# A change to a kernel

A Trainium2 kernel in raw Bass. Each change is traced through the code before it is run; then its result is given, and at the end why.

## The inputs

From the reference program:

~~~python
D_MODEL = 1024
BATCH = 1
SEQ = 512
DEPTH = 2
CHUNK = 64
N_META = 16
HEAD_DIM = 64
N_Q_HEADS = D_MODEL // HEAD_DIM
N_KV_HEADS = N_Q_HEADS // 4
GROUP = N_Q_HEADS // N_KV_HEADS
WINDOW = 128
WINDOW_CHUNKS = WINDOW // CHUNK
CONV_CH = D_MODEL
CONV_K = 31
D_FF = ((8 * D_MODEL // 3 + 127) // 128) * 128
Q_W = N_Q_HEADS * HEAD_DIM
KV_W = N_KV_HEADS * HEAD_DIM
P_IN = 2 * CONV_CH + Q_W + 2 * KV_W + 2 * D_MODEL
EPS = 1e-6
NEG = -1e30
kernel_name = "hybrid_conformer_swa_sink_meta"
_drawn_inputs = setup_inputs
def setup_inputs(seed: int = 0) -> dict:
    key = jax.random.key(seed)
    ks = jax.random.split(key, 24)
    nrm = lambda k, shape, s: jax.random.normal(k, shape, jnp.float32) * s
    gain = lambda k, shape: 1.0 + nrm(k, shape, 0.05)
    return {
        "x": nrm(ks[0], (BATCH, SEQ, D_MODEL), 1.0),
        "meta_tokens": nrm(ks[1], (N_META, D_MODEL), 1.0),
        "ffn1_norm": gain(ks[2], (DEPTH, D_MODEL)),
        "ffn1_w_in": nrm(ks[3], (DEPTH, D_MODEL, 2 * D_FF), D_MODEL ** -0.5),
        "ffn1_w_out": nrm(ks[4], (DEPTH, D_FF, D_MODEL), D_FF ** -0.5),
        "mix_norm": gain(ks[5], (DEPTH, D_MODEL)),
        "w_in": nrm(ks[6], (DEPTH, D_MODEL, P_IN), D_MODEL ** -0.5),
        "gate_bias": nrm(ks[7], (DEPTH, 2 * D_MODEL), 0.02),
        "conv_w": nrm(ks[8], (DEPTH, CONV_K, CONV_CH), CONV_K ** -0.5),
        "conv_b": nrm(ks[9], (DEPTH, CONV_CH), 0.02),
        "conv_ln_g": gain(ks[10], (DEPTH, CONV_CH)),
        "conv_ln_b": nrm(ks[11], (DEPTH, CONV_CH), 0.02),
        "conv_w_out": nrm(ks[12], (DEPTH, CONV_CH, D_MODEL), CONV_CH ** -0.5),
        "q_norm": gain(ks[13], (DEPTH, HEAD_DIM)),
        "k_norm": gain(ks[14], (DEPTH, HEAD_DIM)),
        "attn_sinks": nrm(ks[15], (DEPTH, N_Q_HEADS), 0.5),
        "attn_w_out": nrm(ks[16], (DEPTH, Q_W, D_MODEL), Q_W ** -0.5),
        "w_out": nrm(ks[17], (DEPTH, D_MODEL, D_MODEL), D_MODEL ** -0.5),
        "ffn2_norm": gain(ks[18], (DEPTH, D_MODEL)),
        "ffn2_w_in": nrm(ks[19], (DEPTH, D_MODEL, 2 * D_FF), D_MODEL ** -0.5),
        "ffn2_w_out": nrm(ks[20], (DEPTH, D_FF, D_MODEL), D_FF ** -0.5),
    }
def setup_inputs(seed=0):
    import zlib
    import numpy as np
    out = dict(_drawn_inputs(seed))
    spreads = {}
    factors = {'gate_bias': 8.0,
     'conv_b': 3.191,
     'conv_ln_b': 6.589,
     'q_norm': 8.0,
     'k_norm': 8.0,
     'attn_sinks': 8.0}
    for name, (base, spread) in spreads.items():
        noise = np.random.default_rng([zlib.crc32(name.encode()), seed]).standard_normal(out[name].shape)
        drawn = base * np.exp(spread * noise) if base else spread * noise
        out[name] = __import__('jax').numpy.asarray(drawn.astype(out[name].dtype))
    for name, factor in factors.items():
        out[name] = (out[name] * factor).astype(out[name].dtype)
    return out
~~~

## The kernel

This version passes the check below. Parts that the changes do not touch are left out, as marked.

~~~python
from contextlib import ExitStack
import concourse.bass as bass
from concourse import mybir
F32, F32R = mybir.dt.float32, mybir.dt.float32r
ACT = mybir.ActivationFunctionType
ALU = mybir.AluOpType
AX = mybir.AxisListType
P = 128
DEPTH, D, SEQ, META = 2, 1024, 512, 16
CHUNK, HD, CONV_K = 64, 64, 31
FF = 2816
NT = META + SEQ
# ... lines 13 to 21 left out
NQ, NKV = D // HD, D // HD // 4
GROUPS = NKV
NCH = SEQ // CHUNK
PAD = CHUNK - META
WIN = 2 * CHUNK
# ... lines 27 to 50 left out
B_ATT = B_MIX + GROUPS * GB_N
# ... lines 52 to 61 left out
NPOS = 1 + NCH
SB = 3
NBAT = NPOS // SB
WK = WIN + META
# ... lines 66 to 83 left out
def tok0(pos):
    return 0 if pos == 0 else META + CHUNK * (pos - 1)
def npos(pos):
    return META if pos == 0 else CHUNK
# ... lines 88 to 172 left out
def build(nc, x, params, qk_gain, sinks, pairs, outs6, outs5, mixes, out):
    rows = lambda w: w.rearrange("l (k p) n -> p l k n", p=P)
    ctx = ExitStack()
    with ctx:
        def sb(name, shape, dt=F32, at=ctx):
            return at.enter_context(nc.sbuf_tensor(name, shape, dt))
        def sem(name):
            return ctx.enter_context(nc.semaphore(name))
# ... lines 181 to 202 left out
        sink = sb("sink", [P, DEPTH, GROUPS, 2])
        lsink = sb("lsink", [P, GROUPS, 2])
        qstd = sb("qstd", [P, NPOS, 2])
        qrms, nqrms = sb("qrms", [P, NPOS, 2]), sb("nqrms", [P, NPOS, 2])
# ... lines 207 to 209 left out
        eps1, eps64, halves = sb("eps1", [P, 1]), sb("eps64", [P, 1]), sb("halves", [P, 2])
# ... lines 211 to 236 left out
        qsq = pflat[:, 0:2 * NT].rearrange("p (n j) -> p n j", j=2)
        po = ctx.enter_context(nc.psum_tensor("po", [P, 4, 512], F32))
        pstat = ctx.enter_context(nc.psum_tensor("pstat", [P, 2, 512], F32))
        ptr = ctx.enter_context(nc.psum_tensor("ptr", [P, 512], F32))
        pov = ctx.enter_context(nc.psum_tensor("pov", [P, 512], F32))
        qss = pov[:, 0:2 * NPOS].rearrange("p (n h) -> p n h", h=2)
# ... lines 243 to 287 left out
                return ga[:, 0:KP, :].rearrange("p k n -> p (k n)")
            return tmp[:, :]
        def first_sq(m):
            return ga[:, KP + m % 4, :]
        def ps(n):
            return (n + 1) % 2
        def out_block(s, c, m):
            last = s * KF + CHUNKS[c][1] - 1
            a, b = BLOCKS[m % 2]
            return (s * len(CHUNKS) + c) * NB + m + 1, OUT_UNITS[1 - REGION[last]][m % 3], b - a
        def out_load(s, c, m):
            return (s * len(CHUNKS) + c) * len(range(m % 3, NB, 3)) + m // 3 + 1
        def mix_units(bufs, n):
            return units(bufs, MIX_UNITS[n % 4], 2)
        def mix_turn(l, n):
            return n % 4, (l * NBLK + n) // 4 + 1
        def x7_stage(s):
            return s
        def two(ap):
            return ap.rearrange("p (h n) -> p h n", h=2)
        def two1(ap):
            return ap.rearrange("p k (h n) -> p (k h) n", h=2)
        w_hi, w_neg = [sem(f"w_hi{s}") for s in range(4)], sem("w_neg")
        w_lo = [sem(f"w_lo{s}") for s in range(4)]
        raw_in, raw22_in = [sem(f"raw_in{s}") for s in range(2)], [sem(f"raw22_in{s}") for s in range(2)]
        prm_in, first_lo, sq_used = sem("prm_in"), sem("first_lo"), sem("sq_used")
        a_hi, a_neg, a_lo = sem("a_hi"), sem("a_neg"), [sem(f"a_lo{s}") for s in range(2)]
        a22_hi, a22_neg, a22_lo = sem("a22_hi"), sem("a22_neg"), [sem(f"a22_lo{s}") for s in range(2)]
        s_sum, s_hi, s_lo = sem("s_sum"), sem("s_hi"), sem("s_lo")
        ob_in, ob_hi, ob_lo = [sem(f"ob_in{s}") for s in range(3)], sem("ob_hi"), sem("ob_lo")
        b_done, t_step, x7_hi, x7_lo = sem("b_done"), sem("t_step"), sem("x7_hi"), sem("x7_lo")
        e1_done, e5_done, e6_done = sem("e1_done"), sem("e5_done"), sem("e6_done")
        c11_taken, c12_taken = sem("c11_taken"), sem("c12_taken")
        c22_taken, c21_taken = sem("c22_taken"), sem("c21_taken")
        gate_done, h_done = sem("gate_done"), sem("h_done")
        ffn_taken, res_done = sem("ffn_taken"), sem("res_done")
        blk_used = sem("blk_used")
        out_taken = sem("out_taken")
        x_in = [sem(f"x_in{k}") for k in range(KD)]
        par_in = sem("par_in")
        const_done, halves_done = sem("const_done"), sem("halves_done")
        gkq_done = sem("gkq_done")
        x_hi, x_sq, x_lo = sem("x_hi"), sem("x_sq"), sem("x_lo")
        acc_done = sem("acc_done")
        stat_ready, std_ready, rms_ready = sem("stat_ready"), sem("std_ready"), sem("rms_ready")
        silu_done = sem("silu_done")
# ... lines 334 to 340 stand in the diff
        tanh_done, u_ready = sem("tanh_done"), sem("u_ready")
        s_ready, mask_done, m_ready = sem("s_ready"), sem("mask_done"), sem("m_ready")
        max_step, neg_step = sem("max_step"), sem("neg_step")
        exp_done, p_ready = sem("exp_done"), sem("p_ready")
        tr_ready, pt_ready, pv_done = sem("tr_ready"), sem("pt_ready"), sem("pv_done")
        o_hi, o_lo = sem("o_hi"), sem("o_lo")
        conv_step = sem("conv_step")
        den_step, lay0 = sem("den_step"), sem("lay0")
        ln_acc, ln_mu, ln_d, ln_sq, ln_var = (sem(f"ln_{n}") for n in ("acc", "mu", "d", "sq", "var"))
        ln_std, ln_r, ln_y, ln_silu, ln_hi, ln_lo = (
            sem(f"ln_{n}") for n in ("std", "r", "y", "silu", "hi", "lo"))
        mg_sum, mg_hi, mg_lo = (sem(f"mg_{n}") for n in ("sum", "hi", "lo"))
        fin_out = sem("fin_out")
        block = ctx.enter_context(nc.Block())
        def tile(l, n):
            return l * NBLK + n
        def norm(l, which):
            return l * 3 + which
        def lead(l):
            return 1 if l == LAST else 0
        def place(l, g, pos):
            if l == LAST:
                return l * GROUPS * NPOS + g * (NPOS - 1) + pos - 1
            return (l * GROUPS + g) * NPOS + pos
        def o_from(l, b):
            return tok0(max(b * SB, lead(l)))
        def short(l, g, i):
            return l == LAST and (i < 2 or i > 2 and FILL[g][i - 3][0] in (GA, GB))
        @block.sync
        def _(sp):
            def load_x(k):
                sp.dma_start(resid[:, k, :], x[:, k, :]).then_inc(x_in[k], 16)
            def load_pair(j):
                j0, j1 = run_of(j)
                if j - 2 >= j0:
                    sp.wait_ge(a_hi, j - 1)
                    sp.wait_ge(s_sum, 4 * (j - 1))
                if j in (2, 3):
                    sp.wait_ge(first_lo, j)
                sp.dma_start(raw[:, j % 2, KP:4 * KP, :], pairs[j, :, KP:4 * KP, :]).then_inc(raw_in[j % 2], 16)
                if j - 2 >= j0:
                    sp.wait_ge(a22_hi, j - 1)
                sp.dma_start(raw[:, j % 2, 0:KP, :], pairs[j, :, 0:KP, :]).then_inc(raw22_in[j % 2], 16)
            def load_out(s, c, m):
                count, u, k = out_block(s, c, m)
                sp.wait_ge(blk_used, out_freed(s, c, m))
# ... lines 387 to 407 left out
            for l in range(DEPTH):
                stage(2 * l)
                for g in range(GROUPS):
                    sp.wait_ge(kn_ready, l * GROUPS + g + 1)
# ... lines 412 to 421 left out
        def _(pool):
            nc.gpsimd.memset(eps64[:, :], HD * EPS).then_inc(const_done, 1)
# ... lines 424 to 472 left out
        def _(act):
# ... lines 474 to 564 left out
            def std(l, which):
                act.wait_ge(*((stat_ready, norm(l, which)) if norm(l, which) else (sq_used, KD)))
                post = drops(l, which)
                func(cols(t0[:, :], post), bank(pstat, post), ACT.Sqrt, bias=eps1[:, :], scale=1.0 / D)\
# ... lines 569 to 645 left out
                                act.wait_ge(lay, l + 1)
                            if f == 0 and m in (5, 7):
                                neg(l, B_MIX + (m - 5) // 2)
                            act.wait_ge(res_done, (s * len(CHUNKS) + c) * KD + m + 1)
                            outer(l, m, 1 if f == 0 else 3, R_MIX if f == 0 else None)
            act.wait_ge(const_done, CONSTS)
            func(negm[:, 0, 0:1], eps1[:, :], ACT.Copy).then_inc(pt_ready, 1)
            act.wait_ge(prm_in, 16)
            for m in range(KD):
                act.wait_ge(x_in[m], 16)
                x7_parts(0, 0, 0, m, prm[:, m, R_FFN1 * DEPTH:R_FFN1 * DEPTH + 1])
                if m == 1:
                    base_hi(0)
                if m == 3:
                    base22_hi(0)
                if m == 5:
                    sum_hi(0, 0)
            sum_hi(0, 1)
            base_hi(1)
            def attn_exp(l, g, b, i):
                if b == 0 and i < lead(l):
                    return
                if i == (lead(l) if b == 0 else 0):
                    act.wait_ge(m_ready, (l * GROUPS + g) * NBAT + b + 1)
                for h in range(2):
                    scale, bias = qrms[:, b * SB + i, h:h + 1], negm[:, i, h:h + 1]
                    at = (2 * i + h) * WK
                    func(pw[:, (b + 1) % 2, at:at + WK], score(i, h),
                         ACT.Exp, scale=scale, bias=bias, accum_out=psum[:, i, h:h + 1])
                if i == SB - 1:
                    func(sexp[:, :, :], sdif[:, :, :], ACT.Exp).then_inc(exp_done, 1)
            def take_pt(l, g, pos):
                if pos < lead(l):
                    return
                n = place(l, g, pos)
                act.wait_ge(tr_ready, n + 1)
                act.wait_ge(pv_done, n + 1)
                if pos:
                    func(pt[:, :, :], ptr[:, 0:2 * P].rearrange("p (h n) -> p h n", h=2), ACT.Copy)
                func(ptm[:, :], ptr[0:MB, 2 * P:3 * P], ACT.Copy).then_inc(pt_ready, 1)
            def o_view(ap3, l, b):
                lo_, hi_ = o_from(l, b), tok0(b * SB + SB - 1) + CHUNK
                return ap3[:, :, lo_:hi_], pov[:, 0:384].rearrange("p (j n) -> p j n", j=2)[:, :, 0:hi_ - lo_]
            def take_o(l, g, b):
                act.wait_ge(pv_done, place(l, g, (b + 1) * SB) + 1)
                dst, src = o_view(ah[:, 2 * g:2 * g + 2, :], l, b)
# ... lines 692 to 703 stand in the diff
                    return
                act.wait_ge(out_taken, tile(l, T_MIX) + g * GB_N + i + 3)
                if kind == B:
                    func(t1[:, :], t1[:, :], ACT.Tanh, scale=0.5).then_inc(tanh_done, 1)
                else:
                    buf, row = (ga, R_GA) if kind == GA else (gb, R_GB)
                    a = first(l == LAST)
                    func(buf[:, j, a:], buf[:, j, a:], ACT.Tanh, scale=0.5,
                         bias=lp[:, j, row:row + 1])
            def square_q(l, g, j):
                act.wait_ge(out_taken, tile(l, T_MIX) + g * GB_N + j + 3)
                a = first(l == LAST)
                func(qsq[:, a:, j], qb[:, a:, j], ACT.Square).then_inc(qsq_ready, 1)
            for l in range(DEPTH):
                ffn(l, 0)
                for g in range(GROUPS):
                    def h(i):
                        neg(l, B_MIX + g * GB_N + i + 3)
                    spill = g > 0
                    if spill:
                        take_pt(l, g - 1, 6)
                        take_pt(l, g - 1, 7)
                    if g == 0:
                        std(l, 1)
                        neg(l, B_MIX + 2)
                    h(0)
                    if spill:
                        take_pt(l, g - 1, 8)
                    square_q(l, g, 0)
                    if spill:
                        take_o(l, g - 1, 2)
                    h(1)
                    square_q(l, g, 1)
                    h(2)
                    act.wait_ge(out_taken, tile(l, T_MIX) + g * GB_N + 2 + 3)
                    func(t0[0:HD, :], kvp[0:HD, PAD:], ACT.Square).then_inc(ksq_ready, 1)
                    h(3)
# ... lines 741 to 746 stand in the diff
                    for i in range(SB):
                        attn_exp(l, g, 0, i)
                    h(6)
                    fill_tanh(l, g, 6)
                    h(7)
                    take_pt(l, g, 0)
                    fill_tanh(l, g, 7)
                    attn_exp(l, g, 1, 0)
                    take_pt(l, g, 1)
                    attn_exp(l, g, 1, 1)
                    attn_exp(l, g, 1, 2)
                    h(8)
                    take_pt(l, g, 2)
                    fill_tanh(l, g, 8)
                    attn_exp(l, g, 2, 0)
                    attn_exp(l, g, 2, 1)
                    take_o(l, g, 0)
                    take_pt(l, g, 3)
                    attn_exp(l, g, 2, 2)
                    h(9)
                    take_pt(l, g, 4)
                    fill_tanh(l, g, 9)
                    take_pt(l, g, 5)
                    h(10)
                    take_o(l, g, 1)
                    fill_tanh(l, g, 10)
                g = GROUPS - 1
                for pos in (6, 7, 8):
                    take_pt(l, g, pos)
                take_o(l, g, 2)
                def block_hi(n):
                    neg(l, n + 1)
                block_hi(B_ATT + 2)
                block_hi(B_ATT + 3)
                post = l == LAST
                a = first(post)
                for k in range(KD):
                    act.wait_ge(ln_d, l * KD + k + 1)
                    act.wait_ge(ln_acc, l * LN_SUMS + KD - 1 + max(k - 1, 0))
                    func(sq_m[:, k % 2, a:], cv[:, k, a:], ACT.Square).then_inc(ln_sq, 1)
                    if k == 4:
                        block_hi(B_ATT + 4)
                block_hi(B_ATT + 5)
                act.wait_ge(ln_var, l + 1)
                func(cols(t0[:, :], post), bank(pstat, post), ACT.Sqrt, bias=eps1[:, :], scale=1.0 / D)\
                    .then_inc(ln_std, 1)
                block_hi(B_ATT + 6)
                for k in range(KD):
                    act.wait_ge(ln_y, l * KD + k + 1)
                    func(cv[:, k, a:], cv[:, k, a:], ACT.Silu, scale=lp[:, k, R_LG:R_LG + 1],
                         bias=lp[:, k, R_LB:R_LB + 1]).then_inc(ln_silu, 1)
# ... lines 798 to 823 left out
        def _(pe):
            mm, tr = nc.tensor.matmul, nc.tensor.transpose
            def products(l, n, out_slot, kt, mh_, ml_, begin=True, last=True, before=None, mid=None,
# ... lines 827 to 830 left out
                for k in range(k0, kt):
# ... lines 832 to 835 left out
                    for p, (w, v) in enumerate(((wh, mh_), (wh, ml_), (wl, mh_))):
                        for h, t, width in pieces(post):
                            ins = mm(po[:, 2 * out_slot + h, 0:width], w[:, k, :],
# ... lines 839 to 841 left out
                if done:
                    ins.then_inc(blk_used, 1)
            def seventh(name, j, bank, begin=True, ks=range(KP), before=None):
# ... lines 845 to 848 left out
                for kp in ks:
                    if before:
                        before(kp)
                    for p, (a, b) in enumerate(((hi, x7h), (hi, x7l), (lo, x7h))):
                        ins = mm(bank, a[:, kp, :], b[:, kp, cols7], start=begin and kp == 0 and p == 0,
                                 stop=kp == KP - 1 and p == 2, skip_group_check=True)
                if KP - 1 in ks:
                    ins.then_inc(blk_used, 1)
            def free(l, t):
                pe.wait_ge(out_taken, tile(l, t) + 1)
            def stat(l, which):
                acc = acc_m
                pe.wait_ge(acc_done, norm(l, which) * (KD + 2))
                for h, t, width in pieces(drops(l, which)):
                    ins = mm(pstat[:, h, 0:width], ones[:, :], acc[:, t:t + width], start=True, stop=True)
                ins.then_inc(stat_ready, 1)
            def first_stat(m):
                pe.wait_ge(x_sq, m + 1)
                for h, t, width in pieces(False):
                    ins = mm(pstat[:, h, 0:width], ones[:, :], first_sq(m)[:, t:t + width], start=m == 0,
                             stop=m == KD - 1, skip_group_check=True)
                ins.then_inc(sq_used, 1)
# ... lines 871 to 881 left out
            def out_products(s, c, b, ks):
# ... lines 883 to 887 left out
                for k in ks:
# ... lines 889 to 891 left out
                    for p, (w, v) in enumerate(((hi, hh), (hi, hl), (lo, hh))):
                        for h, x, width in pieces(post):
                            ins = mm(po[:, 2 * ps(m) + h, 0:width], w[:, k, :], v[:, t, x:x + width],
                                     start=t == 0 and p == 0, stop=t == CHUNK_T - 1 and p == 2,
                                     skip_group_check=True)
                if size - 1 in ks:
                    ins.then_inc(blk_used, 1)
# ... lines 899 to 929 left out
                            bank_free(7)
                            if j:
                                pe.wait_ge(c12_taken, j)
                            seventh("P5", j, Z, ks=early, before=x7(2))
                            late = range(KP - 1, KP)
                            seventh("P1", j, X, ks=late, before=tile_pair)
                            seventh("P2", j, Y, ks=late, before=x7(1))
                            seventh("P5", j, Z, ks=late, before=x7(2))
                            if s:
                                stat(l, which)
                        else:
                            seventh("P1", j, X)
                            pe.wait_ge(c11_taken, j)
                            seventh("P2", j, Y)
                            if j == j0:
                                bank_free(7)
                                pe.wait_ge(c12_taken, j)
                            else:
                                late_products(j - 1)
                            pe.wait_ge(s_lo, 2 * j + 1)
                            seventh("P5", j, Z)
                        pe.wait_ge(e1_done, j + 1)
                        seventh("P6", j, X, begin=False)
                        if j > j0:
                            last_product(j - 1)
                        pe.wait_ge(s_lo, 2 * j + 2)
                        pe.wait_ge(e5_done, j + 1)
                        seventh("P3", j, Z, begin=False)
                    before_b = (s * len(CHUNKS) + c) * NB
                    pe.wait_ge(ob_lo, before_b + 1)
                    pe.wait_ge(c21_taken, j1 - 1)
                    pe.wait_ge(h_lo, j1 - 2)
                    out_products(s, c, 0, range(1))
                    late_products(j1 - 1)
                    out_products(s, c, 0, range(1, 2))
                    last_product(j1 - 1)
                    for b in range(NB):
                        pe.wait_ge(ob_lo, before_b + b + 1)
                        m = b // 2
                        if m > 1 and b % 2 == 0:
                            pe.wait_ge(ffn_taken, before_c + m - 1)
                        out_products(s, c, b, range(0 if b else 2, out_block(s, c, b)[2]))
            pe.wait_ge(const_done, CONSTS)
            pe.wait_ge(halves_done, 4)
            tr(ptr[:, 0:P], ident[:, :], ident[:, :]).then_inc(blk_used, 2)
# ... lines 975 to 985 stand in the diff
                for c in range(NCH):
                    tr(ptr[:, c * HD:(c + 1) * HD], kvp[HD:P, c * CHUNK:c * CHUNK + WIN], ident[HD:P, HD:P])
# ... lines 988 to 993 stand in the diff
                    pe.wait_ge(kn_dup, 16 * (l * GROUPS + g + 1))
                else:
                    pe.wait_ge(exp_done, n)
                for i in range(lead(l) if b == 0 else 0, SB):
                    pos = b * SB + i
                    q = qb[:, tok0(pos):tok0(pos) + CHUNK, :].rearrange("p n j -> p (n j)")
                    rows_of = [slice(h * HD, (h + 1) * HD) for h in range(2)]
                    for h, r in enumerate(rows_of):
                        if pos:
                            c = (pos - 1) * WK + (1 - h) * META
                            ins = mm(score(i, h), q[r, :], kw[r, c:c + WK], start=True, stop=True)
                        else:
                            ins = mm(s_meta(i, h), q[r, :], kw[r, 0:META], start=True, stop=True)
                ins.then_inc(s_ready, 1)
            def turn(l, g, pos):
                if pos < lead(l):
                    return
                n = place(l, g, pos)
                b, i = pos // SB, pos % SB
                pe.wait_ge(p_ready, (l * GROUPS + g) * NBAT + b + 1)
                pe.wait_ge(pt_ready, n + 1)
                if pos:
                    for h in range(2):
                        at = (2 * i + h) * WK + h * META
                        tr(ptr[:, h * P:(h + 1) * P], pw[:, (b + 1) % 2, at:at + WIN], ident[:, :])
                at = 2 * i * WK + WIN
                tr(ptr[0:MB, 2 * P:3 * P], pw[:, (b + 1) % 2, at:at + MB], ident[:, :])\
                    .then_inc(tr_ready, 1)
            def mix_values(l, g, pos):
                if pos < lead(l):
                    return
                n = place(l, g, pos)
                b = pos // SB
                pe.wait_ge(pt_ready, n + 2)
                if pos == max(b * SB, lead(l)):
                    pe.wait_ge(o_lo, (l * GROUPS + g) * NBAT + b + 1)
                w, off = npos(pos), tok0(pos) - o_from(l, b)
                dst = pov[:, 0:384].rearrange("p (j n) -> p j n", j=2)[:, :, off:off + w]
                cut = lambda a: a.rearrange("p (n j) -> p j n", j=2)[:, :, 0:w]
                if pos:
                    for h in range(2):
                        mm(dst[h * HD:(h + 1) * HD], vw[:, pos - 1, :], cut(pt[:, h, :]), start=True,
                           stop=False, skip_group_check=True)
                mm(dst, vm[:, :], cut(ptm[:, :]), start=pos == 0, stop=True,
                   skip_group_check=True).then_inc(pv_done, 1)
            def mixer_in(l):
                for g in range(GROUPS):
                    T = lambda pos, gg=g: turn(l, gg, pos)
                    V = lambda pos, gg=g: mix_values(l, gg, pos)
                    S = lambda b, gg=g: scores(l, gg, b)
# ... lines 1044 to 1050 stand in the diff
                            9: do(lambda: V(3), lambda: T(4)), 10: do(lambda: V(5), lambda: T(6))}
                    if g:
                        mids[0] = do(lambda: V(6, before), lambda: T(7, before))
                        ends[0] = do(lambda: V(7, before), lambda: T(8, before))
                        mids[1] = do(lambda: V(8, before))
                    else:
                        mids[0] = do(lambda: stat(l, 1))
                    for i in range(GB_N):
                        n = g * GB_N + i
                        if n < 2:
                            pe.wait_ge(ffn_taken, (2 * l + 1) * len(CHUNKS) * KD - 1 + n)
                        free(l, T_MIX + n)
                        products(l, B_MIX + n, ps(n), KD, xh, xl, mid=mids.get(i),
                                 before=x_tile(l, 1) if n == 0 else None, post=short(l, g, i))
                        if i in ends:
                            ends[i]()
            def attn_out_start(l):
                g = GROUPS - 1
                V = lambda pos: mix_values(l, g, pos)
                T = lambda pos: turn(l, g, pos)
                for m in range(2):
                    free(l, T_ATT + m)
                    products(l, B_ATT + m, ps(m), KD - 2, ah, al, last=False, done=False, post=l == LAST,
                             mid=(lambda: (V(6), T(7))) if m == 0 else (lambda: V(8)))
                    if m == 0:
                        V(7)
                        T(8)
                pe.wait_ge(o_lo, (l + 1) * GROUPS * NBAT + 1)
                for m in range(2):
                    products(l, B_ATT + m, ps(m), KD, ah, al, begin=False, k0=KD - 2, post=l == LAST)
            for l in range(DEPTH):
                post = l == LAST
                ffn(l, 0)
                mixer_in(l)
                attn_out_start(l)
                def ln_sum(count, done):
                    pe.wait_ge(ln_acc, l * LN_SUMS + count)
                    for h, t, width in pieces(post):
                        ins = mm(pstat[:, h, 0:width], ones[:, :], acc_m[:, t:t + width],
                                 start=True, stop=True)
                    ins.then_inc(done, 1)
                ln_sum(KD - 1, ln_mu)
                for m in range(2, KD):
                    free(l, T_ATT + m)
                    products(l, B_ATT + m, ps(m), KD, ah, al, post=post,
                             mid=(lambda: ln_sum(LN_SUMS, ln_var)) if m == 4 else None)
# ... lines 1097 to 1106 left out
        def _(dve):
            tt, ts, stt = nc.vector.tensor_tensor, nc.vector.tensor_scalar, nc.vector.scalar_tensor_tensor
# ... lines 1109 to 1111 left out
            for h in range(2):
                for half in range(2):
                    nc.vector.memset(halves[h * HD:(h + 1) * HD, half:half + 1], float(h == half))\
# ... lines 1115 to 1117 left out
            def x_lo_part(l, which, m, s, gain):
                n = norm(l, which)
                dve.wait_ge(x_hi, l * KD + m + 1)
                stt(xl[:, m, :], resid[:, m, :], gain, xh[:, m, :].bitcast(F32), ALU.mult, ALU.subtract)\
# ... lines 1122 to 1127 left out
            def x7_operands(l, which, s, m):
# ... lines 1129 to 1143 left out
                stt(part(T2), part(T1), -1.0, part(B22), ALU.mult, ALU.subtract).then_inc(t_step, 1)
                dve.wait_ge(t_step, 4 * k + 3)
                stt(part(T4), part(T2), -1.0, part(B21), ALU.mult, ALU.subtract).then_inc(t_step, 1)
# ... lines 1147 to 1205 left out
            def layer_params(l):
                dve.wait_ge(x_sq, norm(l, 0) * KD + KD)
                dve.wait_ge(x7_lo, (2 * l + 1) * KD)
                if l == 0:
                    dve.wait_ge(prm_in, 16)
                    dve.wait_ge(par_in, 32)
                    tt(gkq[:, :], qk[:, 0:DEPTH], qk[:, DEPTH:], ALU.mult).then_inc(gkq_done, 1)
# ... lines 1213 to 1225 left out
                ts(lsink[:, :, :], lsink[:, :, :], -1.0, None, ALU.mult)
                ts(lp[:, :, R_GA:R_GB + 1], lp[:, :, R_GA:R_GB + 1], 0.5, None, ALU.mult).then_inc(lay, 1)
# ... lines 1228 to 1230 left out
            def rms_of(l, which):
                dve.wait_ge(std_ready, norm(l, which) + 1)
                t = first(drops(l, which))
                nc.vector.reciprocal(rms[:, t:], t0[:, t:]).then_inc(rms_ready, 1)
# ... lines 1235 to 1248 left out
            def gate_norm(j, h):
# ... lines 1250 to 1252 left out
                tt(g, g, rms[:, a + h * w:a + (h + 1) * w], ALU.mult).then_inc(gate_done, 1)
# ... lines 1254 to 1260 left out
            def inner(j):
# ... lines 1262 to 1265 left out
                tt(h[:, 0:w], x_bank(j), silu[:, 0:w], ALU.mult).then_inc(c21_taken, 1)
                dve.wait_ge(c22_taken, j + 1)
                tt(h[:, w:], h[:, w:], silu[:, w:], ALU.mult).then_inc(h_done, 1)
            def inner_lo(j):
# ... lines 1270 to 1272 left out
                stt(hl[:, i, a:a + 2 * w], scratch(j)[2], -1.0, hh[:, i, a:a + 2 * w].bitcast(F32), ALU.mult,
                    ALU.subtract).then_inc(h_lo, 1)
            def ffn(l, f):
                s = 2 * l + f
                post = s == STAGES - 1
                for c, (ta, tb) in enumerate(CHUNKS):
# ... lines 1279 to 1324 left out
                    for m in range(KD):
# ... lines 1326 to 1338 left out
                        stt(cols(t0[:, :], post), slot(ps(m), post), 0.5, cols(rms[:, :], post), ALU.mult, ALU.mult)\
# ... lines 1340 to 1347 left out
            def mixer_out(l):
# ... lines 1349 to 1351 left out
                for m in range(KD):
                    if m == 1:
                        sum12(j0)
                        sum43(j0)
                    if m in (2, 3):
                        sum_lo(j0, m - 2)
                    ready(l, B_MO + m)
                    stt(cols(resid[:, m, :], post), slot(ps(m), post), 0.5, cols(resid[:, m, :], post), ALU.mult,
                        ALU.add).then_inc(out_taken, 1)
                    x7_operands(l, 2, 2 * l + 1, m)
            def taps(l, begin, last):
                a = first(l == LAST)
                for j, k in ORDER[begin:last]:
                    u = ub[:, j % U_SLOTS, k + a:k + NT]
                    w = lp[:, j, R_CW + k:R_CW + k + 1]
                    if k == 0:
                        dve.wait_ge(u_ready, l * KD + j + 1)
                        ts(cv[:, j, a:], u, w, lp[:, j, R_CB:R_CB + 1], ALU.mult, ALU.add).then_inc(conv_step, 1)
                    else:
                        dve.wait_ge(conv_step, l * KD * CONV_K + STEP_OF[j, k - 1])
                        stt(cv[:, j, a:], u, w, cv[:, j, a:], ALU.mult, ALU.add).then_inc(conv_step, 1)
            def take(l, g, i):
                n = g * GB_N + i
                ready(l, B_MIX + n)
                if i < 2:
                    dst = qb[:, :, i]
                elif i == 2:
                    dst = kvp[:, PAD:]
                else:
                    kind, j = FILL[g][i - 3]
                    if kind == A:
                        if j >= U_SLOTS:
                            dve.wait_ge(conv_step, l * KD * CONV_K + STEP_OF[j - U_SLOTS, CONV_K - 1])
                        stt(two(ub[:, j % U_SLOTS, CONV_K - 1:]), slot(ps(n)), 0.5, two(rms[:, :]),
                            ALU.mult, ALU.mult).then_inc(out_taken, 1)
                        return
                    dst = t1[:, :] if kind == B else (ga if kind == GA else gb)[:, j, :]
                post = short(l, g, i)
                tt(cols(dst, post), slot(ps(n), post), cols(rms[:, :], post), ALU.mult).then_inc(out_taken, 1)
            def glu(l, g, i):
                if i < 3 or FILL[g][i - 3][0] != B:
                    return 0
                j = FILL[g][i - 3][1]
                dve.wait_ge(tanh_done, l * KD + j + 1)
                u = ub[:, j % U_SLOTS, CONV_K - 1:]
                stt(u, t1[:, :], 1.0, u, ALU.add, ALU.mult).then_inc(u_ready, 1)
                return 1
            windows = kw[0:HD, META:].rearrange("p (c n) -> p c n", n=WK)
            metas = kw[0:HD, :]
# ... lines 1401 to 1411 stand in the diff
                meta = lambda a: a[:, 0:META].rearrange("p (o n) -> p o n", o=1).to_broadcast([HD, NCH + 1, META])
                stt(metas, meta(k), lgkq[:, :], meta(r), ALU.mult, ALU.mult)
                chunks = lambda a, n: a[:, META:META + n * CHUNK].rearrange("p (c n) -> p c n", n=CHUNK)
                n1 = NCH - 1
# ... lines 1416 to 1421 stand in the diff
                dve.wait_ge(s_ready, n + 1)
                if b == 0:
                    for h in range(2):
                        if not lead(l):
                            nc.vector.memset(s_win(0, h), NEG)
                        nc.vector.memset(s_win(1, h)[:, 0:CHUNK], NEG).then_inc(mask_done, 1)
                    dve.wait_ge(mask_done, 2 * (l * GROUPS + g + 1))
                nc.vector.tensor_reduce(smax[:, :, :].rearrange("p i h -> p h i"), scr, AX.X,
                                        ALU.max).then_inc(max_step, 1)
                dve.wait_ge(max_step, n * MAX_STEPS + 1)
                tt(negm[:, :, :], smax[:, :, :], nqrms[:, b * SB:(b + 1) * SB, :], ALU.mult)\
                    .then_inc(max_step, 1)
                dve.wait_ge(max_step, n * MAX_STEPS + 2)
                ns = lsink[:, g:g + 1, :].to_broadcast([P, SB, 2])
                tt(negm[:, :, :], negm[:, :, :], ns, ALU.min).then_inc(neg_step, 1)
                dve.wait_ge(neg_step, n + 1)
                tt(sdif[:, :, :], negm[:, :, :], ns, ALU.subtract).then_inc(m_ready, 1)
            def norm_p(l, g, b):
                n = (l * GROUPS + g) * NBAT + b
                dve.wait_ge(exp_done, n + 1)
                tt(rden[:, :, :], psum[:, :, :], sexp[:, :, :], ALU.add).then_inc(den_step, 1)
                dve.wait_ge(den_step, DEN_STEPS * n + 1)
                nc.vector.reciprocal(rden[:, :, :], rden[:, :, :]).then_inc(den_step, 1)
                dve.wait_ge(den_step, DEN_STEPS * n + 2)
                w = pw[:, (b + 1) % 2, 0:NS].rearrange("p (t k) -> p t k", k=WK)
                rd = rden[:, :, :].rearrange("p i (h o) -> p (i h) o", o=1)
                r = 2 * lead(l) if b == 0 else 0
                tt(w[:, r:, :], w[:, r:, :], rd[:, r:, :].to_broadcast([P, 2 * SB - r, WK]), ALU.mult)\
                    .then_inc(p_ready, 1)
            def o_lo_part(l, g, b):
                dve.wait_ge(o_hi, (l * GROUPS + g) * NBAT + b + 1)
                a, z = o_from(l, b), tok0(b * SB + SB - 1) + CHUNK
                src = pov[:, 0:384].rearrange("p (j n) -> p j n", j=2)[:, :, 0:z - a]
                js = slice(2 * g, 2 * g + 2)
                tt(al[:, js, a:z], src, ah[:, js, a:z].bitcast(F32), ALU.subtract).then_inc(o_lo, 1)
            for l in range(DEPTH):
                ffn(l, 0)
                nc.vector.memset(ub[:, :, 0:CONV_K - 1], 0.0)
                nc.vector.memset(kvp[:, 0:PAD], 0.0)
                nc.vector.memset(kw[0:HD, META:META + CHUNK], 0.0)
                nc.vector.memset(vm[:, :], 0.0)
                rms_of(l, 1)
                dve.wait_ge(rms_ready, norm(l, 1) + 1)
                tap, inputs = 0, 0
                for g in range(GROUPS):
                    for i in range(GB_N):
                        if i == 9:
                            o_lo_part(l, g, 0)
                        take(l, g, i)
                        if i == 1 and g:
# ... lines 1472 to 1477 stand in the diff
                            norm_p(l, g, 0)
                        if i == 8:
                            norm_p(l, g, 1)
                            row_max(l, g, 2)
                        if i == 10:
                            o_lo_part(l, g, 1)
                        n = tap
                        while n < min(tap + TAPS[i], len(ORDER)) and ORDER[n][0] < inputs:
                            n += 1
                        taps(l, tap, n)
                        tap = n
                        inputs += glu(l, g, i)
                        if i == 6:
                            row_max(l, g, 1)
                        if i == 9:
                            norm_p(l, g, 2)
                post = l == LAST
                a = first(post)
                def take_att(m):
                    ready(l, B_ATT + m)
                    stt(cols(gb[:, m, :], post), cols(gb[:, m, :], post), 1.0, slot(ps(m), post), ALU.add, ALU.mult)\
                        .then_inc(out_taken, 1)
                late = len(ORDER) - tap
                taps(l, tap, tap + min(late, LATE))
                if late > LATE:
                    o_lo_part(l, GROUPS - 1, 2)
                    taps(l, tap + LATE, len(ORDER))
                dve.wait_ge(conv_step, (l + 1) * KD * CONV_K)
                n = l * LN_SUMS
                for k in range(1, KD):
                    if k > 1:
                        dve.wait_ge(ln_acc, n + k - 1)
                    tt(acc_m[:, a:], cv[:, 0, a:] if k == 1 else acc_m[:, a:], cv[:, k, a:], ALU.add)\
                        .then_inc(ln_acc, 1)
                    if k == max(1, min(LATE - late, KD - 1)) and late <= LATE:
                        o_lo_part(l, GROUPS - 1, 2)
                take_att(0)
                take_att(1)
                dve.wait_ge(ln_mu, l + 1)
                for k in range(KD + 1):
                    if k < KD:
                        stt(cols(cv[:, k, :], post), bank(pstat, post), -1.0 / D, cols(cv[:, k, :], post), ALU.mult,
                            ALU.add).then_inc(ln_d, 1)
                    if k:
                        dve.wait_ge(ln_sq, l * KD + k)
                        if k == 1:
# ... lines 1524 to 1531 left out
                nc.vector.reciprocal(rms[:, a:], t0[:, a:]).then_inc(ln_r, 1)
                dve.wait_ge(ln_r, l + 1)
                take_att(4)
                for k in range(KD + 1):
                    if k < KD:
                        tt(cv[:, k, a:], cv[:, k, a:], rms[:, a:], ALU.mult).then_inc(ln_y, 1)
# ... lines 1538 to 1545 left out
                for m in range(KD):
# ... lines 1547 to 1549 left out
                    stt(cols(t1[:, :], post), cols(ga[:, m, :], post), 1.0, slot(ps(m), post), ALU.add, ALU.mult)\
# ... lines 1551 to 1557 left out
def laid_out(inputs):
    import numpy as np
    f = {name: np.asarray(a) for name, a in inputs.items()}
    tiles = lambda a: np.ascontiguousarray(a.T.reshape(KD, P, a.shape[0]).transpose(1, 0, 2))
# ... lines 1562 to 1578 left out
    heads = f["attn_sinks"].reshape(DEPTH, GROUPS, 2, 2).transpose(2, 0, 1, 3)
    return {
        "x": tiles(np.concatenate([f["meta_tokens"], f["x"][0]])),
        "params": tiles(np.concatenate(rows)),
        "qk_gain": np.ascontiguousarray(np.concatenate([f["q_norm"], f["k_norm"]]).T),
# ... lines 1584 to 1602 left out
~~~

## The check

Each version is built for the chip and then run in the instruction-level simulator with its race detector on. The run must end, and the outputs must be finite and agree with the reference within bounds. A version can fail by a data race, a semaphore race, a deadlock, NaN or inf, wrong values, a read of memory that it has not written, or a refusal by the build. The simulator fills memory that was never written with NaN and refuses most reads of bytes that still belong to an earlier tile.

## Change 1, to the kernel above

~~~diff
--- before.py
+++ after.py
@@ -334,7 +334,7 @@
         h_hi, h_lo = sem("h_hi"), sem("h_lo")
         lay = sem("lay")
         qsq_ready, ksq_ready = sem("qsq_ready"), sem("ksq_ready")
-        qk_stat = sem("qk_stat")
+        qk_stat, q_stat = sem("qk_stat"), sem("q_stat")
         qstd_ready, kstd_ready, v_ready = sem("qstd_ready"), sem("kstd_ready"), sem("v_ready")
         qrms_ready, krms_ready, kn_ready = sem("qrms_ready"), sem("krms_ready"), sem("kn_ready")
         kn_dup = sem("kn_dup")
@@ -692,12 +692,14 @@
                 func(dst, src, ACT.Copy).then_inc(o_hi, 1)
             def head_std(l, g):
                 act.wait_ge(qk_stat, l * GROUPS + g + 1)
-                func(qstd[:, lead(l):, :], qss[:, lead(l):, :], ACT.Sqrt, bias=eps64[:, :]).then_inc(qstd_ready, 1)
                 func(two(t0[0:HD, :]), pstat[0:HD, :, 0:NH], ACT.Sqrt, bias=eps1[0:HD, :],
                      scale=1.0 / HD).then_inc(kstd_ready, 1)
                 func(vw[:, :, :], ptr[:, :].rearrange("p (c d) -> p c d", d=HD), ACT.Copy)
                 func(vm[0:META, 0:HD], pov[0:META, 64:64 + HD], ACT.Copy)
                 func(vm[:, HD:P], pov[0:MB, 128:128 + HD], ACT.Copy).then_inc(v_ready, 1)
+            def query_std(l, g):
+                act.wait_ge(q_stat, l * GROUPS + g + 1)
+                func(qstd[:, lead(l):, :], qss[:, lead(l):, :], ACT.Sqrt, bias=eps64[:, :]).then_inc(qstd_ready, 1)
             def fill_tanh(l, g, i):
                 kind, j = FILL[g][i - 3]
                 if kind == A:
@@ -741,6 +743,7 @@
                     head_std(l, g)
                     fill_tanh(l, g, 3)
                     h(4)
+                    query_std(l, g)
                     fill_tanh(l, g, 4)
                     h(5)
                     fill_tanh(l, g, 5)
@@ -975,11 +978,7 @@
             mm(ptr[:, 0:1], ident[:, :], ones[:, 0:1], start=True, stop=True).then_inc(pv_done, 1)
             def head_stats(l, g):
                 pe.wait_ge(ksq_ready, l * GROUPS + g + 1)
-                pe.wait_ge(qsq_ready, 2 * (l * GROUPS + g) + 2)
                 pe.wait_ge(o_lo, (l * GROUPS + g) * NBAT + 1)
-                for pos in range(lead(l), NPOS):
-                    mm(qss[:, pos, :], qsq[:, tok0(pos):tok0(pos) + CHUNK, :].rearrange("p n j -> p (n j)"),
-                       halves[:, :], start=True, stop=True)
                 for h in range(2):
                     mm(pstat[0:HD, h, 0:NH], ones[0:HD, 0:HD], t0[0:HD, h * NH:(h + 1) * NH],
                        start=True, stop=True)
@@ -988,6 +987,13 @@
                 tr(pov[0:META, 64:64 + HD], kvp[HD:P, PAD:PAD + META], ident[HD:P, HD:P])
                 tr(pov[0:MB, 128:128 + HD], kvp[HD:P, PAD + META - MB:PAD + META], ident[HD:P, HD:P])\
                     .then_inc(qk_stat, 1)
+            def query_stats(l, g):
+                pe.wait_ge(qsq_ready, 2 * (l * GROUPS + g) + 2)
+                pe.wait_ge(v_ready, l * GROUPS + g + 1)
+                for pos in range(lead(l), NPOS):
+                    ins = mm(qss[:, pos, :], qsq[:, tok0(pos):tok0(pos) + CHUNK, :].rearrange("p n j -> p (n j)"),
+                             halves[:, :], start=True, stop=True)
+                ins.then_inc(q_stat, 1)
             def scores(l, g, b):
                 n = (l * GROUPS + g) * NBAT + b
                 if b == 0:
@@ -1044,7 +1050,7 @@
                     before = g - 1
                     def do(*steps):
                         return lambda: [f() for f in steps]
-                    mids = {7: do(lambda: S(1)), 8: do(lambda: V(0), lambda: T(1)),
+                    mids = {4: do(lambda: query_stats(l, g)), 7: do(lambda: S(1)), 8: do(lambda: V(0), lambda: T(1)),
                             9: do(lambda: V(2), lambda: T(3)), 10: do(lambda: V(4), lambda: T(5))}
                     ends = {3: do(lambda: head_stats(l, g)), 5: do(lambda: S(0)), 7: do(lambda: T(0)),
                             8: do(lambda: V(1), lambda: T(2), lambda: S(2)),
@@ -1401,11 +1407,7 @@
             metas = bass.AP(tensor=metas.tensor, offset=metas.offset, ap=[metas.ap[0], [WK, NCH + 1], [1, META]])
             def head_rms(l, g):
                 n = l * GROUPS + g
-                dve.wait_ge(qstd_ready, n + 1)
-                nc.vector.reciprocal(qrms[:, :, :], qstd[:, :, :]).then_inc(qrms_ready, 1)
                 dve.wait_ge(kstd_ready, n + 1)
-                dve.wait_ge(qrms_ready, n + 1)
-                ts(nqrms[:, :, :], qrms[:, :, :], -1.0, None, ALU.mult)
                 nc.vector.reciprocal(t0[0:HD, :], t0[0:HD, :]).then_inc(krms_ready, 1)
                 dve.wait_ge(krms_ready, n + 1)
                 k, r = kvp[0:HD, PAD:], t0[0:HD, :]
@@ -1416,6 +1418,12 @@
                 stt(windows[:, 1:, 0:CHUNK], chunks(k, n1), lgkq[:, :], chunks(r, n1), ALU.mult, ALU.mult)
                 stt(windows[:, :, CHUNK:WIN], chunks(k, NCH), lgkq[:, :], chunks(r, NCH), ALU.mult, ALU.mult)\
                     .then_inc(kn_ready, 1)
+            def query_rms(l, g):
+                n = l * GROUPS + g
+                dve.wait_ge(qstd_ready, n + 1)
+                nc.vector.reciprocal(qrms[:, :, :], qstd[:, :, :]).then_inc(qrms_ready, 1)
+                dve.wait_ge(qrms_ready, n + 1)
+                ts(nqrms[:, :, :], qrms[:, :, :], -1.0, None, ALU.mult)
             MAX_STEPS, DEN_STEPS = 2, 2
             def row_max(l, g, b):
                 n = (l * GROUPS + g) * NBAT + b
@@ -1472,6 +1480,8 @@
                             o_lo_part(l, g - 1, 2)
                         if i == 3:
                             head_rms(l, g)
+                        if i == 4:
+                            query_rms(l, g)
                         if i == 5:
                             row_max(l, g, 0)
                         if i == 6:
~~~

### Trace

1. Hunks in order.
   - Semaphores: `q_stat` is added.
   - ACT: the `qstd` Sqrt leaves `head_std` for a new `query_std`, which waits `q_stat`. It is called after `h(4)` and reads `qss` in the `pov` bank.
   - PE: `head_stats` loses the `qsq_ready` wait and the nine (eight in the last layer) matmuls into `qss`. They move to `query_stats`, with waits on `qsq_ready` and `v_ready`, run as `mids[4]`.
   - DVE: the `qrms` and `nqrms` work leaves `head_rms` for `query_rms`, called at `i == 4` after `take`.

2. Semaphore values. For l=0, g=0, `query_stats` waits `qsq_ready >= 2` and `v_ready >= 1`. Two `square_q` calls give 2, and one `head_std` gives 1. It adds one to `q_stat`, and `query_std` waits for 1. For l=0, g=2 the values are 6, 3, 3. For l=1, g=3, with GROUPS 4, they are 16, 8, 8. `ins` is bound because `range(lead(l), NPOS)` has nine or eight trips. The increment sits on the last matmul, and the Trainium skill's TensorE page says matmuls complete in program order, so it covers all of them. With compute increments from one producer engine and one consumer engine for each of these semaphores, no count is open to a second meaning.

3. Can the new positions form a cycle? PE ends block 3, runs `head_stats` and increments `qk_stat`. ACT has issued `h(3)` and waits only on that in `head_std`, giving `kstd_ready` and `v_ready`. PE enters block 4: its `free` asks `out_taken` at `T_MIX + 4 + 1`, which is `take(2)`. Its mid waits `v_ready`, which needs nothing from block 4. PE then reaches the block's end and `blk_used`.
   ACT goes on to `fill_tanh(3)`, which needs at most `take(3)`, issued by DVE before `head_rms`. Next is `h(4)`, whose waits are in left-out lines. If it needs block 3 used, that is past; if it needs block 4 used, block 4 still finishes, since no PE step up to there waits on `query_std`. DVE passes `head_rms` on `kstd_ready`, a possible `glu(3)` on the tanh issued before `h(4)`, then `take(4)`, then `query_rms` on `qstd_ready`. `query_std` stands before `fill_tanh(4)`, which asks only `take(4)`, issued before `query_rms`. `glu(4)` comes after both. Every wait points backwards.

4. Does g > 0 change that? `mids[0]`, `mids[1]` and `ends[0]` are set for the previous group; key 4 is untouched. The lambda reads `g` within the same iteration, so the right group is taken. The spill steps finish by block 1, before this point.

5. The `pov` bank. `head_stats` transposes write columns 64:128 and 128:192, and ACT reads them in the two `vm` copies. The new matmuls write columns 0:18 of the same bank, so an overlap with those reads would collide. `pe.wait_ge(v_ready, l * GROUPS + g + 1)` stands before the first; `v_ready` is attached to the last `vm` copy, and ScalarE is strict FIFO. Older readers are `take_o` on ACT and `o_lo_part(g-1, 2)` on DVE at `i == 1`. `head_stats` keeps `pe.wait_ge(o_lo, (l * GROUPS + g) * NBAT + 1)`, earlier on the PE queue. For g=1 that is 4, past the third batch of group 0 given the initial one that the passing counts use.

6. Who next writes `pov` while `query_std` reads it? That is `V(0)` in mid 8 (in the last layer V(0) returns and `V(1)` comes first). It waits `pt_ready` of `take_pt`, issued on ACT after `query_std`. Besides, `turn` waits `p_ready`, which follows exp, `m_ready` and `query_rms`. Blocks 4 to 7 write `po`, and `scores` writes its score views after kn_dup. The exact bank behind `score` is not printed. If it were `pov`, its old order behind the `qss` reader would matter, yet `qss` and the transposes there would already be cut by its writes; `o_view` and `qss` are the printed users of `pov`.

7. That last point deserves a stricter look: formerly `scores(0)` came behind `kn_dup`, hence behind `kn_ready`, hence behind the `qstd` read. Now `kn_ready` is given at `i == 3` without it. Does anything `scores(0)` touches depend on the query chain? It reads `qb` and `kw`. `qb` was written by `take(0)` and `take(1)` and is not altered by the query chain. `kw` is written in `head_rms`. The definitions of `score` and `s_win` are left out and cannot be checked. On other orders: the PE queue puts block 5, and its `free` on `take(3)`, before `S(0)`, which does not cover `query_std`. With the printed buffers, no dependence is lost.

8. `qsq` lives in `pflat[:, 0:2 * NT]`, 1056 words; the allocation of `pflat` is left out, while its name and the placing of the `take_pt` calls point to `pw`. Could an exp overwrite it before the later matmul reads it? `attn_exp(0, ...)` waits `m_ready`; `row_max(0)` waits `s_ready`, increased by PE after block 5, while `query_stats` is in block 4. Batch 1 is later still. In between, the printed ACT and DVE instructions write `t0`, `vw`, `vm`, `kw`, `t1`, `ga`/`gb` or `ub`, not `pw`. Next group's `square_q` follows all exps.

9. Accumulation. Each `qss` matmul has `start=True`, which clears written bits of the whole `pov` bank in its quadrants. No group is open in `pov` at block 4: transposes are finished and `V` has not begun. Open `po` groups of block 4 are in other banks, so their bits stay. Data of the transposes is not needed after `v_ready`.

10. DVE: `nqrms` is written without an increment. Formerly `kn_ready` came after it; now it is the last instruction of `query_rms`. Is the reader in `row_max(0)` at `i == 5` ordered? Between stand `take(5)`, memsets with `mask_done` and a wait on it, then the reduction with `max_step` and `dve.wait_ge(max_step, n * MAX_STEPS + 1)` before the `tt` that reads `nqrms`. The queue is strict FIFO, so a later instruction's completion covers the `ts`. The `qrms` read by that `ts` is covered by `qrms_ready`, which was moved with it.

11. `qrms` as exp scale: ACT waits `m_ready`, whose `tt` comes after `query_rms`. Overwriting it in group g+1 waits `qstd_ready`, issued on ACT after all of group g's exps. `qstd` is overwritten after the same chain, with the old reciprocal long completed.

12. `head_rms` without the two removed waits: `t0` is guarded by `kstd_ready`, and the key multiplications by `krms_ready`. `head_stats` no longer waits `qsq_ready`, but `ksq_ready` is a later ACT increment, so `ptr` keeps its order behind `take_pt(8)` and `pov` behind `take_o`. In the last layer `query_std` skips position 0 and `qrms` reads layer 0's `qstd` there, which is written. Operand shapes and engines are the same as before; `q_stat` costs one semaphore.

13. Weighing: no printed line loses an order, and values are computed from the same data. The riskiest new access is the `qss` write into `pov` beside ACT's `vm` reads, closed by the wait on `v_ready`; second is `nqrms`, closed by `max_step`. What remains open is the unprinted placement of the score banks and `pflat`. The forecast is that the version should pass.

Verdict before the run: it passes the check (chance of passing: 90 in 100).

### Result

The version passed the check. It also gave the right result on a Trainium2 chip.

## Why change 1 passed

A near version failed with a data race:

~~~text
PsumBankConflict: PSUM bank conflict (core 0): PE WRITE(pov) and the earlier Activation READ(pov) both use PSUM bank 7, partitions 0-31, and nothing orders them: the earlier instruction is Activation instruction #331 and engine PE is only synchronized with Activation instructions through #326.
Prior Instruction I-2462 : ACT Activation out=[dt.float32@vm_set+64:[[128, 32], [1, 64]]] in=[dt.float32@pov_set+128:[[512, 32], [1, 64]], 0, 1, 0] func=ActivationFunctionType.Copy  update:S[v_ready]++1
[cut]
~~~

From that version to this one:

~~~diff
--- before.py
+++ after.py
@@ -990,4 +990,5 @@
             def query_stats(l, g):
                 pe.wait_ge(qsq_ready, 2 * (l * GROUPS + g) + 2)
+                pe.wait_ge(v_ready, l * GROUPS + g + 1)
                 for pos in range(lead(l), NPOS):
                     ins = mm(qss[:, pos, :], qsq[:, tok0(pos):tok0(pos) + CHUNK, :].rearrange("p n j -> p (n j)"),
~~~

The easiest place to break it was PSUM bank 7, `pov`. `head_stats` transposes the V rows of `kvp` into columns 64:128 and 128:192. ACT copies them into `vm`, and only the last copy, `func(vm[:, HD:P], pov[0:MB, 128:128 + HD], ACT.Copy)`, carries `.then_inc(v_ready, 1)`. The moved matmuls write `qss`, columns 0:18 of the same bank. Disjoint columns do not help: the skill's PSUM page states that two engines on one bank and quadrant collide at any address.

Before the change, the `qss` matmuls stood ahead of those transposes on the PE queue, and ACT began the copies only after `qk_stat`. Moved behind `qk_stat`, they need a new order, which `pe.wait_ge(v_ready, l * GROUPS + g + 1)` supplies.

The near version lacks just that line. Its `qsq_ready` wait names squares that ACT issued before the copies. The message shows the gap: PE is synchronized only through Activation instruction #326, while #331, reading `pov_set+128` and updating `v_ready`, is unordered with a PE write to `pov`, likely a `qss` matmul. On the DVE side, `query_rms` still precedes `row_max`, and `max_step` orders `nqrms` before its reader.

The trace in hindsight. The forecast was right. Step 5 decided it: same bank, disjoint columns, closed by the `v_ready` wait; the near run reports this hazard. Step 6 is false in "`o_view` and `qss` are the printed users of `pov`": the transposes and `vm` copies of its own step 5, the `dst` of `mix_values` and the `src` of `o_lo_part` use it too. Its closing of the next writer stands, since `V(0)` or `V(1)` comes behind `pt_ready`. Steps 6 and 7 left the bank of `score` open, and step 8 guessed that `pflat` shares `pw`; those definitions are left out. The pass shows no conflict in either for the simulator. Step 8's list of what ACT and DVE write in between is also incomplete: `taps` writes `cv`, and the query chain writes `qstd`, `qrms` and `nqrms`. None of these is `pw`, so its conclusion stands. The counts 6, 3, 3 and 16, 8, 8, and 4 for `o_lo`, recount correctly.

When matmuls into a PSUM bank move behind transposes whose results another engine copies out of that bank, check for a wait that covers the last copy before the first matmul, even where the columns are disjoint.
